# A change to a kernel

A Trainium2 kernel in raw Bass. Each change is traced through the code before it is run; then its result is given, and at the end why.

## The inputs

From the reference program:

~~~python
D_MODEL = 1024
BATCH = 1
SEQ = 1024
DEPTH = 1
PLE_DIM = 256
N_HEADS = 16
N_KV_HEADS = 2
HEAD_DIM = 64
GROUP = N_HEADS // N_KV_HEADS
ATTN_WIDTH = N_HEADS * HEAD_DIM
KV_WIDTH = N_KV_HEADS * HEAD_DIM
CONV_WIDTH = D_MODEL
CONV_KERNEL = 31
WINDOW = 128
BLOCK = 128
ROPE_DIM = HEAD_DIM // 4
ROPE_THETA = 500000.0
N_BRANCH = 2
EPS = 1e-6
MAX_POS_OFFSET = 1024
COL_SIZES = (CONV_WIDTH, CONV_WIDTH, CONV_WIDTH,
             ATTN_WIDTH, KV_WIDTH, KV_WIDTH, ATTN_WIDTH,
             D_MODEL, D_MODEL)
IN_WIDTH = sum(COL_SIZES)
kernel_name = "hybrid_conformer_conv_swa_sink_gated_merge"
_drawn_inputs = setup_inputs
def setup_inputs(seed: int = 0) -> dict:
    key = jax.random.key(seed)
    ks = jax.random.split(key, 20)
    f32 = jnp.float32
    x = jax.random.normal(ks[0], (BATCH, SEQ, D_MODEL), f32)
    p = jax.random.normal(ks[1], (DEPTH, BATCH, SEQ, PLE_DIM), f32)
    offsets = jax.random.randint(ks[2], (BATCH, 1), 0, MAX_POS_OFFSET, dtype=jnp.int32)
    positions = offsets + jnp.arange(SEQ, dtype=jnp.int32)[None, :]
    w_in = jax.random.normal(ks[3], (DEPTH, D_MODEL, IN_WIDTH), f32) * D_MODEL ** -0.5
    ln_pre = 1.0 + 0.05 * jax.random.normal(ks[4], (DEPTH, D_MODEL), f32)
    ln_post = 1.0 + 0.05 * jax.random.normal(ks[5], (DEPTH, D_MODEL), f32)
    w_dw = jax.random.normal(ks[6], (DEPTH, CONV_KERNEL, CONV_WIDTH), f32) * CONV_KERNEL ** -0.5
    b_dw = 0.02 * jax.random.normal(ks[7], (DEPTH, CONV_WIDTH), f32)
    conv_ln_g = 1.0 + 0.05 * jax.random.normal(ks[8], (DEPTH, CONV_WIDTH), f32)
    conv_ln_b = 0.02 * jax.random.normal(ks[9], (DEPTH, CONV_WIDTH), f32)
    w_pw = jax.random.normal(ks[10], (DEPTH, CONV_WIDTH, CONV_WIDTH), f32) * CONV_WIDTH ** -0.5
    sinks = 0.5 * jax.random.normal(ks[11], (DEPTH, N_HEADS), f32)
    w_br_conv = jax.random.normal(ks[12], (DEPTH, CONV_WIDTH, D_MODEL), f32) * CONV_WIDTH ** -0.5
    w_br_attn = jax.random.normal(ks[13], (DEPTH, ATTN_WIDTH, D_MODEL), f32) * ATTN_WIDTH ** -0.5
    w_out = jax.random.normal(ks[14], (DEPTH, D_MODEL, D_MODEL), f32) * D_MODEL ** -0.5
    w_ple_gate = jax.random.normal(ks[15], (DEPTH, D_MODEL, D_MODEL), f32) * D_MODEL ** -0.5
    w_ple_proj = jax.random.normal(ks[16], (DEPTH, PLE_DIM, D_MODEL), f32) * PLE_DIM ** -0.5
    return {"x": x, "p": p, "positions": positions, "w_in": w_in, "ln_pre": ln_pre,
            "ln_post": ln_post, "w_dw": w_dw, "b_dw": b_dw, "conv_ln_g": conv_ln_g,
            "conv_ln_b": conv_ln_b, "w_pw": w_pw, "sinks": sinks, "w_br_conv": w_br_conv,
            "w_br_attn": w_br_attn, "w_out": w_out, "w_ple_gate": w_ple_gate,
            "w_ple_proj": w_ple_proj}
def setup_inputs(seed=0):
    import zlib
    import numpy as np
    out = dict(_drawn_inputs(seed))
    spreads = {}
    factors = {'conv_ln_b': 4.323, 'sinks': 8.0}
    for name, (base, spread) in spreads.items():
        noise = np.random.default_rng([zlib.crc32(name.encode()), seed]).standard_normal(out[name].shape)
        drawn = base * np.exp(spread * noise) if base else spread * noise
        out[name] = __import__('jax').numpy.asarray(drawn.astype(out[name].dtype))
    for name, factor in factors.items():
        out[name] = (out[name] * factor).astype(out[name].dtype)
    return out
~~~

## The kernel

This version passes the check below. Parts that the changes do not touch are left out, as marked.

~~~python
from contextlib import ExitStack
import concourse.bass as bass
from concourse import mybir
F32 = mybir.dt.float32
F32R = mybir.dt.float32r
I32 = mybir.dt.int32
U32 = mybir.dt.uint32
ALU = mybir.AluOpType
ACT = mybir.ActivationFunctionType
AX_X = mybir.AxisListType.X
P = 128
D = 1024
S = 1024
KT = D // P
HALF = 512
# ... lines 16 to 19 left out
NB = S // P
HD = 64
SUB = 32
# ... lines 23 to 33 left out
D0 = 50
# ... lines 35 to 49 left out
NCOL = COL_SGN + 1
def build(nc, dram):
    with ExitStack() as ctx:
        def sem(name):
            return ctx.enter_context(nc.semaphore(name))
        KB = 1024
        start = (nc.sbuf_base + 31) // 32 * 32
        RA, RB, RC, RD, RE = (start + 32 * KB * j for j in range(5))
        W = start + 160 * KB
        G = W + 24 * KB
        def at(name, shape, dt, offset):
            return nc.alloc_sbuf_tensor_at(name, [P] + shape, dt, offset=offset)
        h_hi = at("h_hi", [KT, S], F32R, RA)
        h_lo = at("h_lo", [KT, S], F32R, RB)
# ... lines 64 to 79 left out
        rtmp = at("rtmp", [S], F32, RE + 20 * KB)
        v_t = at("v_t", [S], F32, RE + 24 * KB)
        k_raw = at("k_raw", [S], F32, RE + 28 * KB)
        probs = [at(f"probs{g}", [HEADS // 2, P], F32, RE + KB * (24, 28)[g]) for g in range(2)]
        packs = [at(f"pack{n}", [S], F32, RE + 24 * KB) for n in range(2)]
        pt_all = at("pt_all", [2, HEADS // 2, HD], F32, G + 12 * KB)
        pt_prev = at("pt_prev", [HEADS // 2, HD], F32, RE + 20 * KB)
        gate_val = at("gate_val", [HALF], F32, RE + 22 * KB)
        vstep = at("vstep", [NB - 1, P], F32, RE + 12 * KB)
        o_hi = at("o_hi", [KT, S], F32R, RE)
# ... lines 90 to 93 left out
        y_hi = at("y_hi", [KT, S], F32R, RE)
# ... lines 95 to 98 left out
        x1_hi = at("x1_hi", [KT, S], F32R, RE)
        x1_lo = at("x1_lo", [KT, S], F32R, RD)
        result = at("result", [KT, S], F32, RA)
        ple_all = at("ple_all", [KT, S], F32, RB)
        w_raw = at("w_raw", [2, KT * P], F32, W)
# ... lines 104 to 118 stand in the diff
        small = G + 22 * KB + 4 * ((NCOL + 7) // 8 * 8)
        names = {}
        for name, n in (("half_g", KT), ("half_b", KT), ("mean_sq", 8), ("rstd", 8), ("expo", 8), ("sq_sums", 8), ("sinks", 16),
                        ("smax", 16), ("nmax", 16), ("esink", 16), ("denom", 16), ("rden", 16)):
            names[name] = at(name, [n], F32, small)
            small += 4 * n
# ... lines 125 to 130 stand in the diff
        psb = ctx.enter_context(nc.psum_tensor("psb", [P, 4, HALF], F32))
        consts_loaded = sem("consts_loaded")
# ... lines 133 to 152 left out
        vec = sem("vec")
        pool_own = sem("pool_own")
# ... lines 155 to 160 stand in the diff
        sin_ready = sem("sin_ready")
        rows_squared = sem("rows_squared")
# ... lines 163 to 167 left out
        diag_ready = sem("diag_ready")
        bcast_done = sem("bcast_done")
# ... lines 170 to 173 left out
        csum_done = sem("csum_done")
        x_again = [sem(f"x_again{n}") for n in range(4)]
        ple_loaded = sem("ple_loaded")
        vstep_ready = sem("vstep_ready")
        half_done = sem("half_done")
# ... lines 179 to 184 stand in the diff
        last_roped = sem("last_roped")
        rope_done = sem("rope_done")
# ... lines 187 to 230 left out
        class Chain:
            def __init__(self, eng, s):
                self.eng, self.s, self.base, self.n = eng, s, 0, 0
            def step(self, ins):
                ins.then_inc(self.s, 1)
                self.n += 1
            def wait(self):
                self.eng.wait_ge(self.s, self.base + self.n)
# ... lines 239 to 260 left out
        def _(sp):
            def load_weights(step, slot, need=None):
                if need is not None:
                    sp.wait_ge(w_lo_ready, need)
                sp.dma_start(w_raw[:, slot, :], WALL[:, step, :]).then_inc(w_loaded[slot], 16)
# ... lines 266 to 339 left out
            def store(h, m):
                sp.wait_ge(out_ready[h], m + 1)
                sp.dma_start(OUT[:, m, h * HALF:(h + 1) * HALF],
                             result[:, m, h * HALF:(h + 1) * HALF]).then_inc(stored, 16)
# ... lines 344 to 349 left out
        def _(pe):
            def product(slot, rhs_hi, rhs_lo, ready=None, kts=KT, wslot=0, wk=0, halves=(0, 1), beside=None):
                for k in range(kts):
                    if beside is not None:
                        beside(k)
                    if ready is not None:
                        pe.wait_ge(lo_ready, ready + k + 1)
                    passes = ((w_hi, rhs_hi), (w_lo, rhs_hi), (w_hi, rhs_lo))
                    for n, (w, r) in enumerate(passes):
                        for h in halves:
                            mm = nc.tensor.matmul(psg[:, slot, h * HALF:(h + 1) * HALF],
# ... lines 361 to 363 left out
                mm.then_inc(tile_done, 1)
            def first_pair():
                order = [(slot, k) for k in range(KT - 3) for slot in range(2)]
                order += [(slot, k) for slot in range(2) for k in range(KT - 3, KT)]
                for slot, k in order:
# ... lines 369 to 373 left out
                    for n, (w, r) in enumerate(((w_hi, h_hi), (w_lo, h_hi), (w_hi, h_lo))):
                        if slot == 0 and n == 2:
                            pe.wait_ge(lo_ready, k + 1)
                        for h in range(2):
                            mm = nc.tensor.matmul(psg[:, slot, h * HALF:(h + 1) * HALF], w[:, slot, k * P:(k + 1) * P],
                                                  r[:, k, h * HALF:(h + 1) * HALF],
                                                  start=(k == 0 and n == 0), stop=(k == KT - 1 and n == 2))
                    if k == KT - 1:
                        mm.then_inc(tile_done, 1)
            def tile(a2, j, rhs_hi, rhs_lo, ready=None, halves=(0, 1), beside=None):
                pe.wait_ge(w_lo_ready, a2 * 2 + (j + PLE_STEPS + 1))
                pe.wait_ge(ps_free[j], a2 + 4)
                product(j, rhs_hi, rhs_lo, ready, wslot=j, halves=halves, beside=beside)
            def pairs(first, last, rhs_hi, rhs_lo, ready=None, halves=(0, 1)):
                with pe.Fori(first // 2, last // 2) as i:
                    tile(i, 0, rhs_hi, rhs_lo, ready, halves)
                    tile(i, 1, rhs_hi, rhs_lo, None, halves)
            def late_pair(first, rhs_hi, rhs_lo, ready, half):
                cols_h = slice(half * HALF, (half + 1) * HALF)
                order = [(0, k) for k in range(KT - 1)] + [(1, 0), (1, 1), (1, 2), (0, KT - 1)]
                order += [(1, k) for k in range(3, KT)]
                for slot, k in order:
                    if k == 0:
                        pe.wait_ge(w_lo_ready, first + slot + PLE_STEPS + 1)
                        pe.wait_ge(ps_free[slot], first // 2 + 4)
                    if slot == 0:
                        pe.wait_ge(lo_ready, ready + k + 1)
                    for n, (w, r) in enumerate(((w_hi, rhs_hi), (w_lo, rhs_hi), (w_hi, rhs_lo))):
                        mm = nc.tensor.matmul(psg[:, slot, cols_h], w[:, slot, k * P:(k + 1) * P], r[:, k, cols_h],
                                              start=(k == 0 and n == 0), stop=(k == KT - 1 and n == 2))
                    if k == KT - 1:
                        mm.then_inc(tile_done, 1)
            def norm_pair(first, rhs_hi, rhs_lo, ready, half, h):
                blocks = (range(NB // 2), range(NB // 2, NB))[h]
                def sum_squares(k):
                    if k == 4:
# ... lines 410 to 429 stand in the diff
                cols_k = slice((k * 4 + t % 4) * P, (k * 4 + t % 4 + 1) * P)
                w, r = ((wp_hi, p_hi), (wp_lo, p_hi), (wp_hi, p_lo))[n]
                out = psb[:, 2 + h, :] if slot is None else psg[:, slot, h * HALF:(h + 1) * HALF]
                mm = nc.tensor.matmul(out, w[:, t // 4, cols_k], r[:, k, h * HALF:(h + 1) * HALF],
                                      start=(k == 0 and n == 0), stop=(k == PLE_KT - 1 and n == 2))
                if (k, n, h) == (PLE_KT - 1, 2, 1):
                    mm.then_inc(tile_done, 1)
            def ple_step(t, k):
                for n in range(3):
                    for h in range(2):
                        ple_pass(t, k, n, h)
# ... lines 441 to 449 stand in the diff
                for t in range(3):
# ... lines 451 to 466 left out
            pe.wait_ge(ple_free, 1)
# ... lines 468 to 475 stand in the diff
            first_pair()
            pairs(A0 + 2, Q0, h_hi, h_lo)
            def turn_values(k):
# ... lines 479 to 481 left out
                for c in range(NB):
                    mm = nc.tensor.transpose(psb[:, 2 + c // 4, (c % 4) * P:(c % 4 + 1) * P], v_t[:, c * P:(c + 1) * P], ident[:])
                mm.then_inc(v_turned, 1)
            tile(Q0 // 2, 0, h_hi, h_lo)
            tile(Q0 // 2, 1, h_hi, h_lo, beside=turn_values)
            pairs(Q0 + 2, C0, h_hi, h_lo)
            def scores(p, jp):
# ... lines 489 to 508 left out
                for j2 in range(2):
                    for sub in range(1 if n == 0 else P // SUB):
                        for par in range(2):
# ... lines 512 to 514 left out
                            first, width = (P, P) if n == 0 else (sub * SUB, P + SUB)
                            keys = n * P - P + first
                            mm = nc.tensor.matmul(psb[out_rows, 2 * jp + par, j2 * 2 * P + first:j2 * 2 * P + first + width],
                                                  qo[rows, 4 * g + 2 * jp + j2, queries],
                                                  kdup[rows, g, keys:keys + width], start=True, stop=True)
                mm.then_inc(scores_done, 1)
            def turn(p):
# ... lines 522 to 527 left out
                for jp in range(2):
                    for h in range(4):
                        for side in range(2):
                            queries = slice(side * HD, side * HD + HD)
                            bank, first = turn_place(p, side, jp)
                            mm = nc.tensor.transpose(psg_banks[:, bank, first + h * HD:first + h * HD + HD],
                                                     probs[g][queries, 4 * jp + h, :], ident[queries, queries])
                mm.then_inc(turned, 1)
# ... lines 536 to 545 left out
            def outputs(p):
# ... lines 547 to 561 left out
                for side in range(2):
                    for par in range(2):
                        mm = nc.tensor.matmul(out_of(p, side, par), vmix[:, n, gs], heads_of(pt_all[:, side], par),
                                              start=(n == 0), stop=True)
                mm.then_inc(pv_done, 1)
            def attention(p):
# ... lines 568 to 582 left out
                for k in range(KT):
                    if (p, k) in ((1, 6), (2, 5)):
                        turn(p - 1)
                    for m, (w, r) in enumerate(((w_hi, h_hi), (w_lo, h_hi), (w_hi, h_lo))):
                        mm = nc.tensor.matmul(gate_bank(p), w[:, t % 2, k * P:(k + 1) * P], r[:, k, half],
                                              start=(k == 0 and m == 0), stop=(k == KT - 1 and m == 2))
                mm.then_inc((half_done, tile_done)[h], 1)
# ... lines 590 to 596 left out
                elif k == 5:
                    outputs(LAST_P)
# ... lines 599 to 607 stand in the diff
            pe.wait_ge(o_ready, LAST_P - 1)
            tile(D0 // 2, 0, h_hi, h_lo, beside=attention_end)
            pe.wait_ge(o_ready, 2 * NB)
# ... lines 611 to 617 stand in the diff
            late_pair(H0, m_hi, m_lo, 4 * KT, 0)
            pairs(H0 + 2, H0 + KT, m_hi, m_lo, None, (0,))
# ... lines 620 to 623 left out
            pairs(I0 + 2, I1, x1_hi, x1_lo, None, (0,))
            pairs(I1, TILES, x1_hi, x1_lo, 6 * KT, (1,))
# ... lines 626 to 636 stand in the diff
                own.wait()
                nc.gpsimd.tensor_tensor(rstd[:, c], mean_sq[:, c], expo[:, c], ALU.pow).then_inc(rstd_ready, 1)
# ... lines 639 to 641 left out
            own.step(nc.gpsimd.tensor_tensor(cos_t[:], v_t[:], v_t[:], ALU.mult))
            own.wait()
            nc.gpsimd.tensor_scalar(cos_t[:], cos_t[:], -2.0, 1.0, ALU.mult, ALU.add).then_inc(trig_ready, 1)
            nc.gpsimd.tensor_scalar(sin_t[:], sin_t[:], cols[:, COL_SGN:COL_SGN + 1], None, ALU.mult).then_inc(trig_ready, 1)
            pool.wait_ge(mean_done, 1)
            nc.gpsimd.memset(sums[:], 0.0).then_inc(var_summed, 1)
# ... lines 648 to 651 left out
        def _(act):
            def settled():
                act.nop(nofuse=True)
            def high(a2, j):
                act.wait_ge(w_loaded[j % 2], (a2 + j // 2) * 16 + 16)
                act.wait_ge(tile_done, a2 * 2 + (j + KT - 1))
                nc.scalar.activation(w_hi[:, j % 2, :], w_raw[:, j % 2, :], ACT.Copy).then_inc(w_hi_ready, 1)
# ... lines 659 to 662 left out
            def split_high(dst, k, src, scale=1.0):
                settled()
                nc.scalar.activation(dst[:, k, :], src, ACT.Copy, scale=scale).then_inc(hi_ready, 1)
# ... lines 666 to 668 left out
            nc.scalar.activation(wp_hi[:, 0, 0:FIRST], wp_raw[:, 0, 0:FIRST], ACT.Copy).then_inc(w_first_hi, 1)
            for n, (k, part) in enumerate(P_PARTS):
                if n == 2:
                    act.wait_ge(wp_loaded[0], 16)
                    nc.scalar.activation(wp_hi[:, 0, FIRST:], wp_raw[:, 0, FIRST:], ACT.Copy).then_inc(w_hi_ready, 1)
                act.wait_ge(p_loaded[min(n, 2)], 16)
                nc.scalar.activation(p_hi[:, k, part], p_raw[:, k, part], ACT.Copy).then_inc(p_hi_ready, 1)
            def read_ple(t):
# ... lines 677 to 679 left out
                nc.scalar.activation(ple_out[:, t, :], src, ACT.Copy).then_inc(ple_freed(t), PLE_FREES[t])
# ... lines 681 to 684 left out
            def first_high(j):
                act.wait_ge(w_loaded[j], 16)
                nc.scalar.activation(w_hi[:, j, :], w_raw[:, j, :], ACT.Copy).then_inc(w_hi_ready, 1)
# ... lines 688 to 693 left out
            nc.scalar.activation(wp_hi[:, 1, :], wp_raw[:, 1, :], ACT.Copy).then_inc(w_hi_ready, 1)
# ... lines 695 to 738 left out
            def query_pair(i, conv_over=False):
                for j in range(2):
# ... lines 741 to 745 left out
                    nc.scalar.activation(qo[:, i * 2 + j, :], psg[:, j, :], ACT.Copy).then_inc(ps_free[j], 1)
# ... lines 747 to 750 left out
            nc.scalar.activation(vmix[upper_half], turned_values[upper_half], ACT.Copy).then_inc(v_ready, 1)
            nc.scalar.activation(vmix[lower_half, 1:], turned_values[lower_half, 0:NB - 1], ACT.Copy).then_inc(v_ready, 1)
            nc.scalar.activation(vmix[lower_half, 0, :], turned_values[lower_half, 0, :], ACT.Copy).then_inc(v_ready, 1)
            query_pair(1)
            query_pair(2, True)
            nc.scalar.activation(v_last[lower_half], turned_values[lower_half, NB - 1, :], ACT.Copy).then_inc(v_ready, 1)
            query_pair(KT // 2 - 1)
            def copy_turned(p):
                act.wait_ge(turned, p + 1)
                act.wait_ge(pv_done, p)
                if p == LAST_P:
                    for side in range(2):
                        nc.scalar.activation(pt_all[:, side].rearrange("p h q -> p (h q)"), psg_banks[:, 2 + side, :],
                                             ACT.Copy).then_inc(pt_copied, 1)
                    return
                nc.scalar.activation(pt_all[:, 0].rearrange("p h q -> p (h q)"), psg_banks[:, whole_bank(p), :],
                                     ACT.Copy).then_inc(pt_copied, 1)
                nc.scalar.activation(pt_all[:, 1].rearrange("p (jp h) q -> p jp (h q)", jp=2),
                                     psg_banks[:, bank_pair(p), 0:QUARTER], ACT.Copy).then_inc(pt_copied, 1)
# ... lines 770 to 783 left out
            def copy_outputs(p):
# ... lines 785 to 788 left out
                nc.scalar.activation(qo[:, 4 * g:4 * g + 4, n * P:(n + 1) * P].rearrange("p m (b q) -> p b m q", b=2),
                                     psg_banks[:, bank_pair(p + 1), QUARTER:HALF].rearrange("p b (m q) -> p b m q", m=4), ACT.Copy).then_inc(o_ready, 1)
            def gate_half(p):
# ... lines 792 to 802 left out
                nc.scalar.activation(gate_val[:], gate_bank(p), ACT.Copy).then_inc((half_free, ps_free[n % 2])[h], 1)
# ... lines 804 to 810 left out
            for p in range(2 * NB):
# ... lines 812 to 819 left out
                if p > 0:
                    copy_turned(p - 1)
# ... lines 822 to 827 stand in the diff
            copy_turned(2 * NB - 1)
            spill_gate(NB - 1)
# ... lines 830 to 837 left out
            for m in range(KT):
                a2, j = (D0 + m) // 2, m % 2
# ... lines 840 to 855 left out
                nc.scalar.activation((tanh_t, work)[k % 2][:], conv[:, k, :], ACT.Tanh, bias=half_b[:, k:k + 1],
                                     scale=half_g[:, k:k + 1]).then_inc(ln_tanh, 1)
# ... lines 858 to 864 stand in the diff
                if m == 0:
                    act.wait_ge(tile_done, E0 + KT)
# ... lines 867 to 889 left out
            def x_back(h, k):
                act.dma_start(x_ring[:, k % 4, :], XT[:, k, h * HALF:(h + 1) * HALF]).then_inc(x_again[k % 4], 16)
# ... lines 892 to 901 left out
            def x1_high(h, k):
                half = slice(h * HALF, (h + 1) * HALF)
                act.wait_ge(full_ready, (3 + h) * KT + k + 1)
                nc.scalar.activation(x1_hi[:, k, half], wout[:, k, half], ACT.Copy).then_inc(hi_ready, 1)
# ... lines 906 to 933 left out
        def _(dve):
# ... lines 935 to 938 left out
            def low(step, slot):
                dve.wait_ge(w_hi_ready, step + 1)
                nc.vector.tensor_tensor(w_lo[:, slot, :], w_raw[:, slot, :], w_hi[:, slot, :].bitcast(F32),
                                        ALU.subtract).then_inc(w_lo_ready, 1)
            def tile_low(t):
                low(t + PLE_STEPS, t % 2)
            def split_low(dst, hi, k, src, count, scale=1.0):
                dve.wait_ge(hi_ready, count)
                stt(dst[:, k, :], src, scale, hi[:, k, :].bitcast(F32), ALU.mult, ALU.subtract).then_inc(lo_ready, 1)
            def variance(n, c=slice(0, NB)):
                dve.wait_ge(msq_done, n - 2)
                nc.vector.tensor_scalar(mean_sq[:, c], psb[:, 2, c], 1.0 / D, EPS, ALU.mult, ALU.add).then_inc(msq_ready, 1)
# ... lines 951 to 962 stand in the diff
            for n, (k, part) in enumerate(P_PARTS):
                if n == 2:
                    dve.wait_ge(w_hi_ready, 1)
                    nc.vector.tensor_tensor(wp_lo[:, 0, FIRST:], wp_raw[:, 0, FIRST:], wp_hi[:, 0, FIRST:].bitcast(F32),
                                            ALU.subtract).then_inc(w_lo_ready, 1)
                dve.wait_ge(p_hi_ready, n + 1)
                nc.vector.tensor_tensor(p_lo[:, k, part], p_raw[:, k, part], p_hi[:, k, part].bitcast(F32),
                                        ALU.subtract).then_inc(p_lo_ready, 1)
            def read_ple(t):
                slot = ple_slot(t)
                src = psb[:, 2:4, :].rearrange("p b s -> p (b s)") if slot is None else psg[:, slot, :]
# ... lines 974 to 978 left out
            nc.vector.tensor_tensor(wp_lo[:, 1, :], wp_raw[:, 1, :], wp_hi[:, 1, :].bitcast(F32),
                                    ALU.subtract).then_inc(w_lo_ready, 1)
            read_ple(2)
            first, second = slice(0, NB // 2), slice(NB // 2, NB)
            variance_of_rows(first)
            read_ple(3)
            dve.wait_ge(ident_loaded, 16)
            diagonal(1, first)
            read_ple(4)
            variance_of_rows(second)
            diagonal(2, second, at=NB // 2)
# ... lines 990 to 996 stand in the diff
                    stt(conv[:, k, :], conv[:, k, :], col("ln_pre", k), banks01, ALU.mult, ALU.mult).then_inc(full_ready, 1)
                if k > 0:
                    dve.wait_ge(ple_spilled[k - 1], 16)
                    split_low(h_lo, h_hi, k - 1, conv[:, k - 1, :], k)
            taps = cols[:, COL_TAPS:COL_TAPS + KT * TAPS]
            own.step(nc.vector.tensor_scalar(taps, taps, 0.5, None, ALU.mult))
            own.step(nc.vector.tensor_scalar(half_g[:], cols[:, COL["ln_g"]:COL["ln_g"] + KT], 0.5, None, ALU.mult))
            own.step(nc.vector.tensor_scalar(half_b[:], cols[:, COL["ln_b"]:COL["ln_b"] + KT], 0.5, None, ALU.mult))
            dve.wait_ge(tile_done, KT)
            dve.wait_ge(pos_loaded, 16)
            own.step(nc.vector.tensor_copy(v_t[:], k_raw[:].bitcast(I32)))
            own.wait()
            own.step(nc.vector.tensor_scalar(cos_t[:], v_t[:], cols[:, COL_INV:COL_INV + 1], None, ALU.mult))
            own.wait()
            own.step(nc.vector.tensor_scalar(sin_t[:], cos_t[:], 0.15915494309189535, MAGIC, ALU.mult, ALU.add))
            own.wait()
            own.step(nc.vector.tensor_scalar(sin_t[:], sin_t[:], MAGIC, None, ALU.subtract))
            tile_low(2)
            for part in TWO_PI:
                own.wait()
                own.step(stt(cos_t[:], sin_t[:], -part, cos_t[:], ALU.mult, ALU.add))
            own.wait()
# ... lines 1019 to 1022 left out
            def conv_input(i):
# ... lines 1024 to 1027 left out
                stt(u[i % 2][:, PAD:], tanh_t[:], 1.0, psg[:, 1, :], ALU.add, ALU.mult).then_inc(ps_free[1], 1)
            def add_to_mean(i):
                dve.wait_ge(conv_done, i + 2)
                dve.wait_ge(csum_done, i + 1)
                nc.vector.tensor_tensor(sums[:], sums[:], conv[:, i, :], ALU.add).then_inc(csum_done, 1)
            def conv_steps():
                for i in range(KT):
# ... lines 1035 to 1051 left out
                    own.wait()
# ... lines 1053 to 1065 left out
            def rope(n, rows, columns, loaded):
# ... lines 1067 to 1071 left out
                own.wait()
                own.step(nc.vector.tensor_tensor(rotated, rotated, sin_t[0:rows, columns], ALU.mult))
                own.step(nc.vector.tensor_tensor(t, t, cos_t[0:rows, columns], ALU.mult))
                own.wait()
# ... lines 1076 to 1104 left out
            def maxima(p, jp):
# ... lines 1106 to 1109 left out
                if n == 0:
                    four_scores = probs[g][:, 4 * jp:4 * jp + 4, :]
                    stt(four_scores, heads(upper_q[:], 4), NEG, score_banks(jp)[:, :, P:], ALU.mult, ALU.add).then_inc(prev_used, 1)
# ... lines 1113 to 1118 left out
            def with_sinks(p):
                g8 = slice(8 * (p % 2), 8 * (p % 2) + 8)
                own.wait()
                own.step(stt(smax[:, g8], smax[:, g8], SCALE, sinks[:, g8], ALU.mult, ALU.max))
                own.wait()
                own.step(nc.vector.tensor_scalar(nmax[:, g8], smax[:, g8], -1.0, None, ALU.mult))
                own.wait()
                nc.vector.tensor_tensor(esink[:, g8], sinks[:, g8], smax[:, g8], ALU.subtract).then_inc(max_ready, 1)
            def normalise(p):
# ... lines 1128 to 1131 left out
                own.wait()
                own.step(nc.vector.reciprocal(rden[:, g8], denom[:, g8]))
                own.wait()
                for jp in range(2):
                    hs = four(g, jp)
                    four_probs = probs[g][:, 4 * jp:4 * jp + 4, :]
                    nc.vector.tensor_tensor(four_probs, four_probs,
                                            rden[:, hs].rearrange("p (h a) -> p h a", a=1).to_broadcast([P, 4, P]),
                                            ALU.mult).then_inc(probs_ready, 1)
            def mask_turned(p, side):
# ... lines 1142 to 1146 left out
                nc.vector.tensor_tensor(pt_prev[rows], pt_all[rows, side],
                                        mixed[rows, rows].rearrange("p (a q) -> p a q", a=1).to_broadcast([HD, HEADS // 2, HD]),
                                        ALU.mult).then_inc(pt_masked, 1)
            def gate_half(p):
# ... lines 1151 to 1158 left out
                stt(ring[:, n % 2, half], tanh_t[:, half], 1.0, gate_val[:], ALU.add, ALU.mult).then_inc(gated, 1)
# ... lines 1160 to 1163 left out
            def value_steps():
                dve.wait_ge(v_ready, 4)
                upper_half, lower_half = slice(0, HD), slice(HD, P)
                nc.vector.tensor_tensor(vstep[upper_half], vmix[upper_half, 0:NB - 1, :], vmix[upper_half, 1:NB, :],
                                        ALU.subtract).then_inc(vstep_ready, 1)
                nc.vector.tensor_tensor(vstep[lower_half, 0:NB - 2, :], vmix[lower_half, 2:NB, :], vmix[lower_half, 1:NB - 1, :],
                                        ALU.subtract).then_inc(vstep_ready, 1)
                nc.vector.tensor_tensor(vstep[lower_half, NB - 2, :], v_last[lower_half], vmix[lower_half, NB - 1, :],
                                        ALU.subtract).then_inc(vstep_ready, 1)
            for p in range(2 * NB):
# ... lines 1174 to 1183 left out
                    rope_in_place(KT - 1, LAST_PARTS[2], 3, rtmp[:, 0:2 * P], rtmp[:, 2 * P:4 * P])
                if p == 2:
# ... lines 1186 to 1191 stand in the diff
                    mask_turned(p - 1, 1)
                normalise(p)
# ... lines 1194 to 1197 left out
            def centre(c):
                dve.wait_ge(mean_done, 1)
                stt(conv[:, c, :], banks01, -1.0 / D, conv[:, c, :], ALU.mult, ALU.add).then_inc(centred, 1)
            def add_to_variance(c):
                dve.wait_ge(sq_made, c + 1)
                dve.wait_ge(var_summed, c + 1)
                nc.vector.tensor_tensor(sums[:], sums[:], ring[:, c % 2, :], ALU.add).then_inc(var_summed, 1)
            own.wait()
            for m in range(KT):
# ... lines 1207 to 1213 stand in the diff
                dve.wait_ge(ps_free[j], a2 + 5)
                nc.vector.tensor_tensor(qo[:, m, :], qo[:, m, :], work[:], ALU.mult).then_inc(full_ready, 1)
# ... lines 1216 to 1218 left out
                split_low(o_lo, o_hi, m, qo[:, m, :], m + (KT + 1), 0.5)
                if m < KT // 2:
# ... lines 1221 to 1227 stand in the diff
                own.step(nc.vector.tensor_scalar(conv[:, k, :], conv[:, k, :], col("ln_g", k), col("ln_b", k), ALU.mult, ALU.add))
                own.wait()
                stt(conv[:, k, :], (tanh_t, work)[k % 2][:], 1.0, conv[:, k, :], ALU.add, ALU.mult).then_inc(ln_full, 1)
# ... lines 1231 to 1235 left out
            for m in range(KT):
# ... lines 1237 to 1247 left out
                stt(merged[:, m, :], ring[:, j, :], 1.0, psg[:, j, :], ALU.add, ALU.mult).then_inc(ps_free[j], 1)
                tile_low(E0 + m + 2)
            c_low(KT - 1)
            with dve.Fori(0, KT // 2) as i:
                for j in range(2):
# ... lines 1253 to 1255 left out
                    nc.vector.tensor_tensor(work[:], psg[:, j, :], ring[:, j, :], ALU.mult).then_inc(ps_free[j], 1)
                    low(i * 2 + (j + F0 + 2 + PLE_STEPS), j)
                    split_low(y_lo, y_hi, m, work[:], m + (3 * KT + 1), 0.5)
            with dve.Fori(0, KT // 2) as i:
                for j in range(2):
# ... lines 1261 to 1263 left out
                    stt(work[:], ring[:, j, :], 1.0, psg[:, j, :], ALU.add, ALU.mult).then_inc(ps_free[j], 1)
# ... lines 1265 to 1268 left out
            own.step(nc.vector.memset(sums[:], 0.0))
            own.wait()
            def add_square(a2, j, m, h):
                half = slice(h * HALF, (h + 1) * HALF)
                dve.wait_ge(ps_free[j], a2 + 5)
                dve.wait_ge(sq_used, m + h * KT)
# ... lines 1275 to 1281 stand in the diff
                nc.vector.tensor_tensor(wout[:, k, half], wout[:, k, half], x_ring[:, k % 4, :], ALU.add).then_inc(full_ready, 1)
            def x1_low(h, k):
                half = slice(h * HALF, (h + 1) * HALF)
                dve.wait_ge(hi_ready, (5 + h) * KT + k + 1)
                nc.vector.tensor_tensor(x1_lo[:, k, half], wout[:, k, half], x1_hi[:, k, half].bitcast(F32),
                                        ALU.subtract).then_inc(lo_ready, 1)
# ... lines 1288 to 1292 left out
            def gate_tiles(h, ms):
                half = slice(h * HALF, (h + 1) * HALF)
                for m in ms:
                    dve.wait_ge(ps_free[m % 2], (I0 + h * KT + m) // 2 + 5)
                    own.step(stt(result[:, m, half], result[:, m, half], 1.0, ple_all[:, m, half], ALU.add, ALU.mult))
                own.wait()
                for m in ms:
                    stt(result[:, m, half], result[:, m, half], 0.5, wout[:, m, half], ALU.mult, ALU.add).then_inc(out_ready[h], 1)
            with dve.Fori(0, KT // 2) as i:
                for j in range(2):
                    add_square(i + H0 // 2, j, i * 2 + j, 0)
                    low(i * 2 + (j + H0 + 2 + PLE_STEPS), j)
# ... lines 1305 to 1318 stand in the diff
            for m in range(KT):
                if m < KT - 2:
# ... lines 1321 to 1326 left out
def kernel(x, p, positions, w_in, ln_pre, ln_post, w_dw, b_dw, conv_ln_g, conv_ln_b,
# ... lines 1328 to 1336 left out
    first = np.stack([glu, val, gconv, gattn], axis=2).reshape(P, 4 * KT, KT * P)
    ple = k_major(np.asarray(w_ple_proj)[0]).reshape(P, PLE_STEPS, 4, PLE_KT, P).transpose(0, 1, 3, 2, 4).reshape(P, PLE_STEPS, KT * P)
    weights = np.concatenate([ple, first, k, v, q, cgate, agate] +
# ... lines 1340 to 1347 left out
    part, free = np.arange(P)[:, None], np.arange(P)[None, :]
# ... lines 1349 to 1368 left out
~~~

## The check

Each version is built for the chip and then run in the instruction-level simulator with its race detector on. The run must end, and the outputs must be finite and agree with the reference within bounds. A version can fail by a data race, a semaphore race, a deadlock, NaN or inf, wrong values, a read of memory that it has not written, or a refusal by the build. The simulator fills memory that was never written with NaN and refuses most reads of bytes that still belong to an earlier tile. The race detector takes semaphore waits and drains, with what follows from them, as order. Queue order serves between TensorE's matmuls and transposes, except in the row-tile case below; on another engine it does not order a compute instruction's write after an earlier compute instruction's read, whatever the distance. It also counts as data races, when nothing orders them, two engines on one PSUM bank and 32-partition quadrant, reads included; two matmuls from different row tiles of one tiling mode into one bank and quadrant; and two Pool instructions in which different Q7 cores both read or both write the same 16 partitions, the cores being counted from each operand's start partition. A wait on an engine's compute instruction covers its earlier compute instructions. Most reads of SBUF or PSUM bytes last written under another tensor's name are refused, padding included.

## Change 1, to the kernel above

~~~diff
--- before.py
+++ after.py
@@ -104,15 +104,19 @@
         w_hi = at("w_hi", [2, KT * P], F32R, W + 8 * KB)
         w_lo = at("w_lo", [2, KT * P], F32R, W + 16 * KB)
         tanh_t = at("tanh_t", [S], F32, G)
-        diag = at("diag", [NB, P], F32, G)
-        diag_ln = at("diag_ln", [NB, P], F32, G + 4 * KB)
+        diag_hi = at("diag_hi", [NB, P], F32R, G)
+        diag_lo = at("diag_lo", [NB, P], F32R, G + 4 * KB)
+        diag_ln_hi = at("diag_ln_hi", [NB, P], F32R, G + 4 * KB)
+        diag_ln_lo = at("diag_ln_lo", [NB, P], F32R, G + 8 * KB)
         x_ring = at("x_ring", [4, HALF], F32, G + 4 * KB)
         ring = at("ring", [2, S], F32, G + 4 * KB)
         work = at("work", [S], F32, G + 12 * KB)
         square = at("square", [HALF], F32, G + 14 * KB)
         sums = at("sums", [S], F32, G + 16 * KB)
+        sums_lo = at("sums_lo", [S], F32R, G + 16 * KB)
+        sums_hi = at("sums_hi", [S], F32R, RE + 16 * KB)
         ident = at("ident", [P], F32, G + 20 * KB)
-        ones = at("ones", [P], F32, G + 20 * KB + 512)
+        ones = at("ones", [P], F32R, G + 20 * KB + 512)
         mixed = at("mixed", [P], F32, G + 21 * KB)
         upper_q = at("upper_q", [P], F32, G + 21 * KB + 512)
         cols = at("cols", [NCOL], F32, G + 22 * KB)
@@ -125,6 +129,9 @@
         half_g, half_b, mean_sq, rstd, expo, sq_sums = (names[n] for n in (
             "half_g", "half_b", "mean_sq", "rstd", "expo", "sq_sums"))
         sinks, smax, nmax, esink, denom, rden = (names[n] for n in ("sinks", "smax", "nmax", "esink", "denom", "rden"))
+        rstd_hi = at("rstd_hi", [NB], F32R, small)
+        rstd_lo = at("rstd_lo", [NB], F32, small + 4 * NB)
+        small += 8 * NB
         v_last = cols[:, COL_TAPS:COL_TAPS + P]
         assert small <= nc.sbuf_usable_end
         psg = ctx.enter_context(nc.psum_tensor("psg", [P, 2, S], F32))
@@ -155,6 +162,7 @@
         sq_made = sem("sq_made")
         trig_ready = sem("trig_ready")
         init_done = sem("init_done")
+        ones_rounded = sem("ones_rounded")
         p_hi_ready = sem("p_hi_ready")
         p_lo_ready = sem("p_lo_ready")
         ang_ready = sem("ang_ready")
@@ -179,6 +187,9 @@
         half_free = sem("half_free")
         gated = sem("gated")
         mean_done = sem("mean_done")
+        sums_hi_ready = sem("sums_hi_ready")
+        sums_lo_ready = sem("sums_lo_ready")
+        diag_lo_ready = sem("diag_lo_ready")
         centred = sem("centred")
         packed = [sem(f"packed{n}") for n in range(2)]
         unpacked = [sem(f"unpacked{n}") for n in range(2)]
@@ -410,20 +421,22 @@
                         mean_square(sq_used, (h + 1) * KT, blocks)
                 def roots(k):
                     if k == 1:
-                        broadcast(h + 4, (h,))
+                        broadcast(h + 4, (h,), diag_hi, diag_hi[:, NB // 2:])
                 tile(first // 2, 0, rhs_hi, rhs_lo, ready, (half,), sum_squares)
                 tile(first // 2, 1, rhs_hi, rhs_lo, None, (half,), roots)
             def mean_square(ready, count, blocks=range(NB), bank=2):
                 pe.wait_ge(ready, count)
                 for c in blocks:
-                    mm = nc.tensor.matmul(psb[:, bank, c:c + 1], sums[:, c * P:(c + 1) * P], ones[:, 0:1],
+                    mm = nc.tensor.matmul(psb[:, bank, c:c + 1], sums[:, c * P:(c + 1) * P], ones[:, 0:1].bitcast(F32),
                                           start=True, stop=True)
                 mm.then_inc(msq_done, 1)
-            def broadcast(n, banks=(0, 1), source=diag, first=0):
-                pe.wait_ge(diag_ready, n)
-                dg = source[:].rearrange("p c q -> p (c q)")
-                for h, bank in enumerate(banks, first):
-                    mm = nc.tensor.matmul(psb[:, bank, :], ones[:], dg[:, h * HALF:(h + 1) * HALF], start=True, stop=True)
+            def broadcast(n, banks=(0, 1), hi=diag_hi, lo=diag_lo):
+                for part, (source, ready) in enumerate(((hi, diag_ready), (lo, diag_lo_ready))):
+                    pe.wait_ge(ready, n)
+                    dg = source[:].rearrange("p c q -> p (c q)")
+                    for h, bank in enumerate(banks):
+                        mm = nc.tensor.matmul(psb[:, bank, :], ones[:], dg[:, h * HALF:(h + 1) * HALF],
+                                              start=(part == 0), stop=(part == 1))
                 mm.then_inc(bcast_done, 1)
             def ple_pass(t, k, n, h):
                 slot = ple_slot(t)
@@ -441,9 +454,9 @@
             def ple_tile(t):
                 for k in range(PLE_KT):
                     ple_step(t, k)
-            pe.wait_ge(init_done, 1)
+            pe.wait_ge(ones_rounded, 1)
             for n in range(WARM_UP):
-                nc.tensor.matmul(psb[:, 0, 0:P], ones[:], ones[:], start=True, stop=True)
+                nc.tensor.matmul(psb[:, 0, 0:P], ones[:].bitcast(F32), ones[:].bitcast(F32), start=True, stop=True)
             for k, h in ((0, 0), (0, 1), (1, 0)):
                 pe.wait_ge((w_first_hi, w_hi_ready)[k], 1)
                 pe.wait_ge(p_hi_ready, 2 * k + h + 1)
@@ -468,8 +481,7 @@
             ple_tile(5)
             pe.wait_ge(ps_free[1], 2)
             ple_step(6, 0)
-            broadcast(1, (0,))
-            broadcast(2, (1,), first=1)
+            broadcast(2)
             ple_step(6, 1)
             pe.wait_ge(ple_free, 2)
             ple_tile(7)
@@ -599,9 +611,12 @@
             def conv_mean(k):
                 if k != 1:
                     return
-                pe.wait_ge(csum_done, KT + 1)
-                for h in range(2):
-                    mm = nc.tensor.matmul(psb[:, h, :], ones[:], sums[:, h * HALF:(h + 1) * HALF], start=True, stop=True)
+                pe.wait_ge(sums_hi_ready, 1)
+                pe.wait_ge(sums_lo_ready, 1)
+                for part, source in enumerate((sums_hi[:], sums_lo[:])):
+                    for h in range(2):
+                        mm = nc.tensor.matmul(psb[:, h, :], ones[:], source[:, h * HALF:(h + 1) * HALF],
+                                              start=(part == 0), stop=(part == 1))
                 mm.then_inc(mean_done, 1)
             pe.wait_ge(half_free, NB)
             pe.wait_ge(pt_copied, 2 * LAST_P)
@@ -611,7 +626,7 @@
             tile(D0 // 2, 1, h_hi, h_lo, beside=conv_mean)
             pairs(D0 + 2, D0 + 6, h_hi, h_lo)
             tile(D0 // 2 + 3, 0, h_hi, h_lo, beside=lambda k: mean_square(var_summed, KT + 1) if k == 1 else None)
-            tile(D0 // 2 + 3, 1, h_hi, h_lo, beside=lambda k: broadcast(3, source=diag_ln) if k == 1 else None)
+            tile(D0 // 2 + 3, 1, h_hi, h_lo, beside=lambda k: broadcast(3, hi=diag_ln_hi, lo=diag_ln_lo) if k == 1 else None)
             pairs(E0, F0, o_hi, o_lo, KT)
             pairs(F0, G0, c_hi, c_lo, 2 * KT)
             pairs(G0, H0, y_hi, y_lo, 3 * KT)
@@ -626,11 +641,11 @@
         @block.gpsimd
         def _(pool):
             own = Chain(pool, pool_own)
-            nc.gpsimd.memset(ones[:], 1.0).then_inc(init_done, 1)
+            nc.gpsimd.memset(ones[:].bitcast(F32), 1.0).then_inc(init_done, 1)
             own.step(nc.gpsimd.memset(expo[:], -0.5))
-            pool.wait_ge(init_done, 1)
+            pool.wait_ge(ones_rounded, 1)
             own.wait()
-            own.step(nc.gpsimd.tensor_tensor(rstd[:], ones[:, 0:NB], expo[:], ALU.pow))
+            own.step(nc.gpsimd.tensor_tensor(rstd[:], ones[:, 0:NB].bitcast(F32), expo[:], ALU.pow))
             nc.gpsimd.memset(sums[:], 0.0).then_inc(csum_done, 1)
             def rsqrt(n, c=slice(0, NB)):
                 pool.wait_ge(msq_ready, n)
@@ -822,6 +837,9 @@
                 exps(p)
                 if p > 0 and p % 2 == 0:
                     spill_gate(p // 2 - 1)
+                if p == 12:
+                    act.wait_ge(csum_done, KT + 1)
+                    nc.scalar.activation(sums_hi[:], sums[:], ACT.Copy).then_inc(sums_hi_ready, 1)
             gate_half(2 * NB - 1)
             next_high(2 * NB - 1)
             copy_outputs(2 * NB - 2)
@@ -858,7 +876,7 @@
             def c_high(k):
                 act.wait_ge(ln_full, k + 1)
                 split_high(c_hi, k, conv[:, k, :], 0.5)
-            act.wait_ge(bcast_done, 3)
+            act.wait_ge(bcast_done, 2)
             for m in range(KT):
                 a2, j = (E0 + m) // 2, m % 2
                 load_gate(m, j, a2)
@@ -951,12 +969,21 @@
             def variance_of_rows(c):
                 dve.wait_ge(rows_squared, c.stop)
                 nc.vector.tensor_scalar(mean_sq[:, c], sq_sums[:, c], 1.0 / D, EPS, ALU.mult, ALU.add).then_inc(msq_ready, 1)
-            def diagonal(n, c=slice(0, NB), into=diag, at=0):
+            def diagonal(n, c=slice(0, NB), hi=diag_hi, lo=diag_lo, at=0):
                 k = c.stop - c.start
                 dve.wait_ge(rstd_ready, n)
-                nc.vector.tensor_tensor(into[:, at:at + k, :], ident[:].rearrange("p (a q) -> p a q", a=1).to_broadcast([P, k, P]),
-                                        rstd[:, c].rearrange("p (c a) -> p c a", a=1).to_broadcast([P, k, P]),
-                                        ALU.mult).then_inc(diag_ready, 1)
+                def scaled(into, factors, ready):
+                    nc.vector.tensor_tensor(into[:, at:at + k, :], ident[:].rearrange("p (a q) -> p a q", a=1).to_broadcast([P, k, P]),
+                                            factors[:, c].rearrange("p (c a) -> p c a", a=1).to_broadcast([P, k, P]),
+                                            ALU.mult).then_inc(ready, 1)
+                own.step(nc.vector.tensor_copy(rstd_hi[:, c], rstd[:, c]))
+                scaled(hi, rstd, diag_ready)
+                own.wait()
+                own.step(nc.vector.tensor_tensor(rstd_lo[:, c], rstd[:, c], rstd_hi[:, c].bitcast(F32), ALU.subtract))
+                own.wait()
+                scaled(lo, rstd_lo, diag_lo_ready)
+            dve.wait_ge(init_done, 1)
+            nc.vector.tensor_copy(ones[:], ones[:].bitcast(F32)).then_inc(ones_rounded, 1)
             dve.wait_ge(w_first_hi, 1)
             nc.vector.tensor_tensor(wp_lo[:, 0, 0:FIRST], wp_raw[:, 0, 0:FIRST], wp_hi[:, 0, 0:FIRST].bitcast(F32),
                                     ALU.subtract).then_inc(w_first_lo, 1)
@@ -990,7 +1017,7 @@
             tile_low(0)
             tile_low(1)
             dve.wait_ge(consts_loaded, 16)
-            dve.wait_ge(bcast_done, 2)
+            dve.wait_ge(bcast_done, 1)
             for k in range(KT + 1):
                 if k < KT:
                     dve.wait_ge(x_loaded[k], 16)
@@ -1186,6 +1213,9 @@
                     rope_in_place(KT - 1, LAST_PARTS[3], 4, rtmp[:, 0:2 * P], rtmp[:, 2 * P:4 * P])
                 if p == 3:
                     value_steps()
+                if p == 14:
+                    dve.wait_ge(sums_hi_ready, 1)
+                    nc.vector.tensor_tensor(sums_lo[:], sums[:], sums_hi[:].bitcast(F32), ALU.subtract).then_inc(sums_lo_ready, 1)
                 if p > 0:
                     mask_turned(p - 1, 0)
                     next_low(p - 1)
@@ -1207,7 +1237,7 @@
                 a2, j = (D0 + m) // 2, m % 2
                 if m == 6:
                     variance(3)
-                    diagonal(3, into=diag_ln)
+                    diagonal(3, hi=diag_ln_hi, lo=diag_ln_lo)
                 dve.wait_ge(tanh_ready, m + (2 * KT + 1))
                 stt(work[:], tanh_t[:], 1.0, psg[:, j, :], ALU.add, ALU.mult).then_inc(ps_free[j], 1)
                 tile_low(D0 + m + 2)
@@ -1221,7 +1251,7 @@
                     add_to_variance(2 * m)
                     add_to_variance(2 * m + 1)
             def norm_scale(k):
-                dve.wait_ge(bcast_done, 3)
+                dve.wait_ge(bcast_done, 2)
                 nc.vector.tensor_tensor(conv[:, k, :], conv[:, k, :], banks01, ALU.mult).then_inc(ln_scaled, 1)
             def norm_finish(k):
                 dve.wait_ge(ln_tanh, k + 1)
@@ -1275,7 +1305,7 @@
                 nc.vector.tensor_tensor(sums[:, half], sums[:, half], square[:], ALU.add).then_inc(sq_used, 1)
             def x1_full(h, k):
                 half = slice(h * HALF, (h + 1) * HALF)
-                dve.wait_ge(bcast_done, 4 + h)
+                dve.wait_ge(bcast_done, 3 + h)
                 own.step(stt(wout[:, k, half], wout[:, k, half], col("ln_post", k), psb[:, h, :], ALU.mult, ALU.mult))
                 own.wait()
                 dve.wait_ge(x_again[k % 4], 16 * (2 * h + k // 4 + 1))
@@ -1305,14 +1335,14 @@
             for m in range(KT):
                 if m == 0:
                     variance(4, slice(0, NB // 2))
-                    diagonal(4, slice(0, NB // 2))
+                    diagonal(4, slice(0, NB // 2), lo=diag_hi[:, NB // 2:])
                 some_x1(0, m)
                 add_square((H0 + KT + m) // 2, m % 2, m, 1)
                 tile_low(H0 + KT + m + 2)
             for m in range(KT):
                 if m == 0:
                     variance(5, slice(NB // 2, NB))
-                    diagonal(5, slice(NB // 2, NB))
+                    diagonal(5, slice(NB // 2, NB), lo=diag_hi[:, NB // 2:])
                 some_x1(1, m)
                 tile_low(I0 + m + 2)
             dve.wait_ge(ple_loaded, 32)
~~~

### Trace

1. The diff, hunk by hunk.
- Buffers: `diag` becomes `diag_hi` (G) and `diag_lo` (G+4K). `diag_ln` becomes `diag_ln_hi` (G+4K) and `diag_ln_lo` (G+8K). `sums_lo` aliases `sums` (G+16K), `sums_hi` is at RE+16K, and `ones` turns F32R.
- `rstd_hi`, `rstd_lo`: 64 bytes more.
- New semaphores: `ones_rounded`, `sums_hi_ready`, `sums_lo_ready`, `diag_lo_ready`.
- PE: `broadcast` accumulates hi then lo; early broadcasts 1 and 2 merge; `conv_mean` takes two parts; `mean_square` and warm-up bitcast `ones`.
- Pool: bitcasts, and a wait on `ones_rounded`.
- ACT: `sums_hi` at p 12; `bcast_done` 3 becomes 2.
- DVE: rounds `ones`; `diagonal` makes two parts; `sums_lo` at p 14; `bcast_done` waits drop by one.

2. Space. G is start+184K and the columns begin at 206K. The names hold 6*8+6*16 = 144 words, 576 bytes, and with the new 64 this is 640. The definition of `COL_SGN`, on which `NCOL` rests, is left out. Taps are 8*31 = 248 and five named groups of 8 make 40, so with a few singles about 290, rounded to 296 words, 1184 bytes. 1184+640 = 1824 against 2048 if the usable end is 208 KiB. It fits on that count, though the exact NCOL is not printed.

3. `ones`. Pool's memset increments `init_done`; DVE waits 1, then `tensor_copy(ones[:], ones[:].bitcast(F32))` increments `ones_rounded`. PE and Pool wait on that. The copy's source and destination coincide exactly, so a two-port mode reads each address before writing it. The name stays `ones` under every bitcast, and 1.0 survives rounding. Does DVE need anything from PE or Pool first? It needs only the memset, so there is no cycle.

4. `bcast_done`. One increment per call: `broadcast(2)` gives 1, `broadcast(3)` gives 2, norm h=0 gives 3, h=1 gives 4. The waits are DVE 1, ACT 2, `norm_scale` 2, and `x1_full` 3+h. Each matches. `diag_ready` and `diag_lo_ready` each rise once per `diagonal` call, 1 to 5, against waits of 2, 3, 4, 5.

5. Early broadcast. `diagonal(1, first)` fills blocks 0-3, and `diagonal(2, second, at=NB // 2)` fills 4-7 of both parts. PE waits for 2 on hi, writes banks 0 and 1 with start, waits for 2 on lo, and adds with stop. The groups sit in separate banks, so one `first_mm` does not clear the other's bits; the Trainium skill's PSUM page puts the zero region at one bank. The DVE makes both diagonals before its `bcast_done` wait, and the old code also needed both at this place, so no cycle appears.

6. Inside `diagonal`. `own.step(copy rstd_hi)`, hi diagonal, `own.wait()`, subtract into `rstd_lo`, `own.wait()`, lo diagonal. Both reads after writes have waits, as the VectorE page requires. Is hi the same number as `rstd_hi`? Ident times `rstd` rounded to F32R on writing equals the copy's rounding, so hi+lo restores `rstd` closely.
Do later calls overwrite `rstd_lo` while it is read? Calls 1 and 2 use disjoint columns; before call 3 DVE has waited `bcast_done` 1, which follows PE's wait on `diag_lo_ready`. Call 4 comes after `norm_scale`'s wait for 2, call 5 after `x1_full(0, …)` has waited for 3. `rstd_hi`'s reader is an own step that is waited on.

7. `diag_lo` against its neighbours. It lies in ring slot 0, bytes G+4K to G+8K. PE reads it before `first_pair`; the printed ring writers belong to attention and later, behind `tile_done`, which covers earlier PE reads. An early resident of those bytes under a left-out name cannot be checked.

8. `diag_ln_lo` on ring slot 1. `add_to_variance(7)` reads that slot at m=3 on DVE, and queue order does not order a later DVE write. At m=6 `variance(3)` waits `msq_done`, whose PE matmuls waited `var_summed` KT+1, given by that very read. Ordered. Afterwards ACT waits `bcast_done` 2 before `load_gate` refills the ring, and broadcast 3 has read both parts by then.

9. Norm. `diagonal(4, slice(0, 4), lo=diag_hi[:, 4:])` writes hi to blocks 0-3 and lo to blocks 4-7, all under `diag_hi`. For h=0 `broadcast(4, (0,), …)` enumerates from 0, so it reads columns 0:512 of each into bank 0. For h=1, factors are `rstd[:, 4:8]`, `at` is 0, and bank 1 is written. That agrees. `x_ring` starts at G+4K, clear of these bytes. Is call 5's overwrite ordered after broadcast 4's reads? `bcast_done` 3 closes it. G+2K to G+4K last held `tanh_t`, whose printed readers (`norm_finish` among them) lie several stages earlier.

10. `sums` in the convolution mean. ACT at p=12 waits `csum_done` KT+1 (one memset plus eight adds), then writes `sums_hi`. DVE at p=14 waits `sums_hi_ready`, which also orders its write after ACT's read and its read after its own adds. It subtracts in place into `sums_lo`, same addresses element by element. PE waits both parts. Pool's memset of `sums` follows `mean_done`, so no read of `sums` meets bytes named `sums_lo`: `mean_square` and `add_to_variance` come after the memset.
Can ACT's wait deadlock? It would only if a sums add came after DVE's work for p=12; the calls of `add_to_mean` are left out. `query_pair(2, True)`, with its `conv_over` argument, comes before attention and suggests the convolution ends earlier.

11. `sums_hi` at RE+16K to RE+20K. Printed residents: `vstep` ends at RE+15.5K, `rtmp`, `pt_prev` and `gate_val` start at RE+20K. Whatever lies there comes from lines 64 to 79, unseen. `vstep` is written at p=3 just after the last rope at p=2, which suggests the rope tables occupied that area and are dead by p=12. Later `o_hi` block 4 covers it at m=4 of the D tiles; ACT reaches that only after `tile_done` of tile D0+1, in which `conv_mean` ran at k=1.

12. Operand legality. F32R times F32R with N=512 matches the other products; `mean_square` and warm-up are F32 on both sides. ACT and DVE write F32R in SBUF as elsewhere. No Pool instruction touches PSUM.

13. Weighing. No fault is found in the printed lines. The riskiest new access is `sums_lo` written over `sums`, closed by `dve.wait_ge(sums_hi_ready, 1)` and Pool's `mean_done` wait. What remains is the unseen resident at RE+16K, the place of `add_to_mean`, and the space total. The forecast is a pass.

Verdict before the run: it passes the check (chance of passing: 80 in 100).

### Result

The version passed the check.

## Why change 1 passed

A near version read memory that it had not written, or went out of bounds:

~~~text
RuntimeError: Attempt to read data for sbuf tensor ones_r_109 (id: 66) accessed memory that's potentially conflicting with
  - ones_108 (line 61, 
~~~

From that version to this one (the hunks that bear on the fault; 2 others are left out):

~~~diff
--- before.py
+++ after.py
@@ -117,6 +117,5 @@
         sums_hi = at("sums_hi", [S], F32R, RE + 16 * KB)
         ident = at("ident", [P], F32, G + 20 * KB)
-        ones = at("ones", [P], F32, G + 20 * KB + 512)
-        ones_r = at("ones_r", [P], F32R, G + 20 * KB + 512)
+        ones = at("ones", [P], F32R, G + 20 * KB + 512)
         mixed = at("mixed", [P], F32, G + 21 * KB)
         upper_q = at("upper_q", [P], F32, G + 21 * KB + 512)
@@ -164,4 +163,5 @@
         trig_ready = sem("trig_ready")
         init_done = sem("init_done")
+        ones_rounded = sem("ones_rounded")
         p_hi_ready = sem("p_hi_ready")
         p_lo_ready = sem("p_lo_ready")
@@ -436,5 +436,5 @@
                     dg = source[:].rearrange("p c q -> p (c q)")
                     for h, bank in enumerate(banks):
-                        mm = nc.tensor.matmul(psb[:, bank, :], ones_r[:], dg[:, h * HALF:(h + 1) * HALF],
+                        mm = nc.tensor.matmul(psb[:, bank, :], ones[:], dg[:, h * HALF:(h + 1) * HALF],
                                               start=(part == 0), stop=(part == 1))
                 mm.then_inc(bcast_done, 1)
@@ -614,7 +614,7 @@
                 pe.wait_ge(sums_hi_ready, 1)
                 pe.wait_ge(sums_lo_ready, 1)
-                for part, source in enumerate((sums_hi, sums_lo)):
+                for part, source in enumerate((sums_hi[:], sums_lo[:])):
                     for h in range(2):
-                        mm = nc.tensor.matmul(psb[:, h, :], ones_r[:], source[:, h * HALF:(h + 1) * HALF],
+                        mm = nc.tensor.matmul(psb[:, h, :], ones[:], source[:, h * HALF:(h + 1) * HALF],
                                               start=(part == 0), stop=(part == 1))
                 mm.then_inc(mean_done, 1)
@@ -642,9 +642,9 @@
         def _(pool):
             own = Chain(pool, pool_own)
-            nc.gpsimd.memset(ones[:], 1.0).then_inc(init_done, 1)
+            nc.gpsimd.memset(ones[:].bitcast(F32), 1.0).then_inc(init_done, 1)
             own.step(nc.gpsimd.memset(expo[:], -0.5))
-            pool.wait_ge(init_done, 1)
+            pool.wait_ge(ones_rounded, 1)
             own.wait()
-            own.step(nc.gpsimd.tensor_tensor(rstd[:], ones[:, 0:NB], expo[:], ALU.pow))
+            own.step(nc.gpsimd.tensor_tensor(rstd[:], ones[:, 0:NB].bitcast(F32), expo[:], ALU.pow))
             nc.gpsimd.memset(sums[:], 0.0).then_inc(csum_done, 1)
             def rsqrt(n, c=slice(0, NB)):
@@ -983,4 +983,6 @@
                 own.wait()
                 scaled(lo, rstd_lo, diag_lo_ready)
+            dve.wait_ge(init_done, 1)
+            nc.vector.tensor_copy(ones[:], ones[:].bitcast(F32)).then_inc(ones_rounded, 1)
             dve.wait_ge(w_first_hi, 1)
             nc.vector.tensor_tensor(wp_lo[:, 0, 0:FIRST], wp_raw[:, 0, 0:FIRST], wp_hi[:, 0, 0:FIRST].bitcast(F32),
~~~

The easiest place to break was `ones`, which now serves plain fp32 reads and F32R matmuls over the same bytes. The version keeps one tensor, `ones = at("ones", [P], F32R, G + 20 * KB + 512)`. Pool fills it through `ones[:].bitcast(F32)`, and DVE rounds it with `nc.vector.tensor_copy(ones[:], ones[:].bitcast(F32)).then_inc(ones_rounded, 1)`. Every write and read therefore carries the name `ones`, and the `ones_rounded` waits put PE and Pool readers after the copy.

The near version declared `ones` and `ones_r` at the same offset. Only `ones` was written, by the memset, while `broadcast` and `conv_mean` read `ones_r[:]`. The message names exactly that pair: a read of `ones_r_109` conflicting with `ones_108`. Which matmul met it is not printed; likely the one in `broadcast`, which stands earlier on PE. The deciding rule is the check's own: most reads of bytes last written under another tensor's name are refused.

`sums_lo` shares bytes with `sums` too, but DVE writes it under its own name before PE reads it. That the near version would still read 1.0 on a chip is likely, not run.

The trace in hindsight. The forecast was right. Step 3 decided it: "The name stays `ones` under every bitcast" is the point that the near version's refusal tests, and step 10 asks the same of `sums_lo`. Step 13 ranked `sums_lo` as riskier than `ones`.

Step 11 holds one slip: it has `gate_val` start at RE+20K, while the code places it at `RE + 22 * KB`; either place lies above `sums_hi`, so its conclusion stands. Recounted: 144 + 16 words are 640 bytes; `bcast_done` runs 1 to 4; `csum_done` reaches 9; `vstep` ends at RE+15.5K.

Step 2 (`NCOL`), step 7 (earlier residents), step 10 (calls of `add_to_mean`) and step 11 (residents at RE+16K) rested on left-out lines or a guess. The pass settles for the simulator that the space suffices, ACT's wait at `p == 12` does not hang, and no reported conflict arises there.

To carry over. When a constant must be read in a second dtype, check that each read uses the tensor name that last wrote those bytes: a bitcast of one tensor keeps it, while a second tensor at the same offset needs its own write first.
